# A change to a kernel

A Trainium2 kernel in Tile. Each change is traced through the code before it is run; then its result is given, and at the end why.

## The inputs

From the reference program:

~~~python
D_MODEL = 1024
BATCH = 1
SEQ = 512
DEPTH = 2
EXPAND = 2
MIX_WIDTH = EXPAND * D_MODEL
GMLP_WIDTH = MIX_WIDTH // 2
GMLP_GROUPS = 4
GMLP_GROUP_DIM = GMLP_WIDTH // GMLP_GROUPS
GMLP_CHUNK = 128
ATTN_WIDTH = MIX_WIDTH // 2
HEAD_DIM = 128
N_Q_HEADS = ATTN_WIDTH // HEAD_DIM
N_KV_HEADS = 2
GQA_GROUP = N_Q_HEADS // N_KV_HEADS
KV_WIDTH = N_KV_HEADS * HEAD_DIM
WINDOW = 128
ATTN_BLOCK = 128
HGRN_WIDTH = MIX_WIDTH
HGRN_HEAD_DIM = 128
HGRN_HEADS = HGRN_WIDTH // HGRN_HEAD_DIM
HGRN_CHUNK = 64
EPS = 1e-6
N_EVEN = (DEPTH + 1) // 2
N_ODD = DEPTH // 2
EVEN_SPLITS = [GMLP_WIDTH, GMLP_WIDTH, GMLP_WIDTH, ATTN_WIDTH, KV_WIDTH, KV_WIDTH, ATTN_WIDTH]
ODD_SPLITS = [HGRN_WIDTH] * 5
IN_EVEN = sum(EVEN_SPLITS)
IN_ODD = sum(ODD_SPLITS)
kernel_name = "hybrid_gmlp_swa_hgrn2_encoder"
F32 = jnp.float32
_first_inputs = setup_inputs
_narrow_inputs = setup_inputs
~~~

The reference program's inputs, by name, type and shape:

~~~text
x: float32 [1, 512, 1024]
norm_g_even: float32 [1, 1024]
w_in_even: float32 [1, 1024, 5632]
gmlp_ln_g: float32 [1, 1024]
gmlp_ln_b: float32 [1, 1024]
gmlp_w_s: float32 [1, 4, 128, 128]
gmlp_b_s: float32 [1, 4, 128]
attn_sink: float32 [1, 8]
w_out_even: float32 [1, 2048, 1024]
norm_g_odd: float32 [1, 1024]
w_in_odd: float32 [1, 1024, 10240]
hgrn_gamma_fwd: float32 [2, 2048]
hgrn_gamma_bwd: float32 [2, 2048]
hgrn_head_norm_g: float32 [1, 2048]
w_out_odd: float32 [1, 2048, 1024]
final_norm_g: float32 [1024]
~~~

## The kernel

This version passes the check below.

~~~python
from collections import deque
from contextlib import ExitStack
import concourse.bass as bass
import concourse.tile as tile
from concourse import mybir
from concourse.bass import ts
from concourse.masks import make_identity
from concourse._compat import with_exitstack
F32 = mybir.dt.float32
F32R = mybir.dt.float32r
BF16 = mybir.dt.bfloat16
I32 = mybir.dt.int32
AF = mybir.ActivationFunctionType
ALU = mybir.AluOpType
AX = mybir.AxisListType
P = 128
S = 512
NT = 4
D = 1024
KT = 8
EPS = 1e-6
HEADS = 16
NQ = 8
SCALE = 128 ** -0.5
FAR = 1e30
SLOT = 8
class Weights:
    def __init__(self, tc, pool, dma_ahead, split_ahead, raw_bufs, bufs):
        self.tc, self.nc, self.pool = tc, tc.nc, pool
        self.dma_ahead, self.split_ahead = dma_ahead, split_ahead
        self.raw_bufs, self.bufs = raw_bufs, bufs
        self.src, self.raw, self.ready = [], {}, {}
        self.n_dma = self.n_split = self.n_used = 0
    def add(self, ap):
        self.src.append(ap)
    def _dma(self):
        ap = self.src[self.n_dma]
        t = self.pool.tile(list(ap.shape), F32, tag="wraw", name="wraw", bufs=self.raw_bufs)
        self.nc.sync.dma_start(out=t, in_=ap)
        self.raw[self.n_dma] = t
        self.n_dma += 1
    def _split(self):
        i = self.n_split
        raw = self.raw.pop(i)
        hi = self.pool.tile(list(raw.shape), F32R, tag="whi", name="whi", bufs=self.bufs)
        lo = self.pool.tile(list(raw.shape), F32R, tag="wlo", name="wlo", bufs=self.bufs)
        self.nc.scalar.copy(hi, raw)
        self.nc.vector.tensor_tensor(out=lo, in0=raw, in1=hi.bitcast(F32), op=ALU.subtract)
        self.ready[i] = (hi, lo)
        self.n_split += 1
    def ahead(self, extra=0):
        n = len(self.src)
        while self.n_dma < min(n, self.n_used + self.dma_ahead + extra):
            self._dma()
        while self.n_split < min(n, self.n_used + self.split_ahead + extra):
            self._split()
    def take(self):
        self.n_used += 1
        self.ahead()
        return self.ready.pop(self.n_used - 1)
@with_exitstack
def tile_encoder(ctx, tc, x, nge, wie, lng, lnb, ws, bs, sink, woe, ngo, wio, gaf, gab, hng, woo, fng, out):
    nc = tc.nc
    x = x[0]
    out = out[0]
    wie, woe, wio, woo = wie[0], woe[0], wio[0], woo[0]
    cp = ctx.enter_context(tc.tile_pool(name="const", bufs=1))
    wp = ctx.enter_context(tc.tile_pool(name="weights", bufs=1))
    act = ctx.enter_context(tc.tile_pool(name="acts", bufs=1))
    pm = ctx.enter_context(tc.tile_pool(name="pm", bufs=4, space=bass.MemoryType.PSUM))
    pq = ctx.enter_context(tc.tile_pool(name="pq", bufs=4, space=bass.MemoryType.PSUM))
    def mm_bank():
        return pm.tile([P, 512], F32, tag="mm", name="mm")
    def sm_bank():
        return pq.tile([P, 512], F32, tag="sm", name="sm")
    W = Weights(tc, wp, dma_ahead=7, split_ahead=3, raw_bufs=4, bufs=4)
    OU, OV, OZA, OQ, OKV, OZB = 0, 1024, 2048, 3072, 4096, 4608
    def cols(w, c0, n):
        return w[:, c0:c0 + n].rearrange("(k p) n -> p k n", p=P)
    def add_tcols(w, c0):
        W.add(cols(w, c0, P))
    def add_nat(w, c0):
        for j in range(4):
            W.add(cols(w[2 * j * P:(2 * j + 2) * P], c0, 512))
    def add_out(w, k0, nk=4):
        for nh in range(2):
            for j in range(nk // 2):
                r0 = (k0 + 2 * j) * P
                W.add(cols(w[r0:r0 + 2 * P], nh * 512, 512))
    xs = []
    for t in range(NT):
        xt = act.tile([P, D], F32, tag=f"x{t}", name=f"x{t}")
        nc.sync.dma_start(out=xt, in_=x[ts(t, P), :])
        xs.append(xt)
    def bcast_row(pool, row, n, tag):
        t = pool.tile([P, n], F32, tag=tag, name=tag)
        nc.gpsimd.dma_start(out=t, in_=row.partition_broadcast(P))
        return t
    gain = bcast_row(cp, nge[0], D, "gain")
    ident = cp.tile([P, P], F32, tag="ident", name="ident")
    make_identity(nc, ident)
    mhalf = cp.tile([P, 4], F32, tag="mhalf", name="mhalf")
    nc.gpsimd.memset(mhalf, -0.5)
    small = ctx.enter_context(tc.tile_pool(name="small", bufs=4))
    def rstd_of(ss, n, scale, name):
        v = small.tile([P, n], F32, tag=name + "v", name=name + "v")
        nc.vector.tensor_scalar(out=v, in0=ss, scalar1=scale, scalar2=EPS, op0=ALU.mult, op1=ALU.add)
        r = small.tile([P, n], F32, tag=name + "r", name=name + "r")
        nc.gpsimd.tensor_tensor(out=r, in0=v, in1=mhalf[:, :n], op=ALU.pow)
        return r
    hhi = act.tile([P, KT, S], F32R, tag="hhi", name="hhi")
    hlo = act.tile([P, KT, S], F32R, tag="hlo", name="hlo")
    def norm_tile(xt, g, pool, tag="h"):
        h = pool.tile([P, D], F32, tag=tag, name="h", bufs=1)
        ss = small.tile([P, 1], F32, tag="ss", name="ss")
        nc.scalar.activation(h, xt, AF.Square, accum_out=ss)
        r = rstd_of(ss, 1, 1.0 / D, "nr")
        nc.vector.scalar_tensor_tensor(out=h, in0=xt, scalar=r, in1=g, op0=ALU.mult, op1=ALU.mult)
        return h
    def norm_to_hT(t, g, pool):
        h = norm_tile(xs[t], g, pool)
        for kq in range(2):
            ps = sm_bank()
            for j in range(4):
                nc.tensor.transpose(ps[:, ts(j, P)], h[:, ts(4 * kq + j, P)], ident)
            pv = ps.rearrange("p (j t) -> p j t", j=4)
            hv = hhi[:, 4 * kq:4 * kq + 4, ts(t, P)]
            nc.scalar.copy(hv, pv)
            nc.vector.tensor_tensor(out=hlo[:, 4 * kq:4 * kq + 4, ts(t, P)], in0=pv, in1=hv.bitcast(F32), op=ALU.subtract)
    side, waiting = [], deque()
    count = [0]
    def tick():
        while waiting and len(side) < 3:
            side.append([waiting.popleft(), 1])
        for job in list(side):
            job[1] -= 1
            if job[1] <= 0:
                try:
                    job[1] = next(job[0])
                except StopIteration:
                    side.remove(job)
    def spawn(gen, delay=1):
        if len(side) < 3:
            side.append([gen, delay])
        else:
            waiting.append(gen)
    def tick_until(cond):
        while not cond():
            assert side or waiting
            tick()
    def mm3(ps, ops):
        n = len(ops)
        for i, (l, r) in enumerate(ops):
            nc.tensor.matmul(ps, lhsT=l, rhs=r, start=(i == 0), stop=(i == n - 1))
            count[0] += 1
            if count[0] % SLOT == 0:
                tick()
    def t_block():
        whi, wlo = W.take()
        ps = mm_bank()
        ops = []
        for k in range(KT):
            ops += [(whi[:, k], hhi[:, k]), (whi[:, k], hlo[:, k]), (wlo[:, k], hhi[:, k])]
        mm3(ps, ops)
        return ps
    def nat_blocks(evac):
        pieces = [W.take() for _ in range(4)]
        for t in range(NT):
            ps = mm_bank()
            ops = []
            for k in range(KT):
                whi, wlo = pieces[k // 2]
                a, b = hhi[:, k, ts(t, P)], hlo[:, k, ts(t, P)]
                ops += [(a, whi[:, k % 2]), (a, wlo[:, k % 2]), (b, whi[:, k % 2])]
            mm3(ps, ops)
            evac(t, ps)
    def out_blocks(acat, done=None):
        nk = len(acat)
        if done is None:
            order = [(nh, t) for nh in range(2) for t in range(NT)]
        else:
            order = [(nh, t) for t in range(NT) for nh in range(2)]
        pieces = {}
        for nh, t in order:
            if nh not in pieces:
                pieces[nh] = [W.take() for _ in range(nk // 2)]
            ps = mm_bank()
            ops = []
            for k in range(nk):
                ahi, alo = acat[k]
                whi, wlo = pieces[nh][k // 2]
                a, b = ahi[:, ts(t, P)], alo[:, ts(t, P)]
                ops += [(a, whi[:, k % 2]), (a, wlo[:, k % 2]), (b, whi[:, k % 2])]
            mm3(ps, ops)
            xv = xs[t][:, ts(nh, 512)]
            nc.vector.tensor_tensor(out=xv, in0=ps, in1=xv, op=ALU.add)
            if done is not None and nh == 1:
                done(t)
    def split_act(pool, src, bufs):
        ahi = pool.tile([P, S], F32R, tag="ahi", name="ahi", bufs=bufs)
        alo = pool.tile([P, S], F32R, tag="alo", name="alo", bufs=bufs)
        nc.scalar.copy(ahi, src)
        nc.vector.tensor_tensor(out=alo, in0=src, in1=ahi.bitcast(F32), op=ALU.subtract)
        return ahi, alo
    add_nat(wie, OKV)
    add_nat(wie, OV)
    add_nat(wie, OV + 512)
    plan0 = [("head", h) for h in range(6)] + [("out", 8)] + [("head", 6), ("head", 7), ("gate", 0), ("gate", 1), ("out", 12)]
    plan0 += [("gate", c) for c in range(2, 8)] + [("out", 0), ("out", 4)]
    for kind, i in plan0:
        if kind == "head":
            add_tcols(wie, OQ + i * P)
            add_tcols(wie, OZB + i * P)
        elif kind == "gate":
            add_tcols(wie, OZA + i * P)
            add_tcols(wie, OU + i * P)
        else:
            add_out(woe, i)
    HW = 2048
    OQ1, OF1, OB1, OI1, OZ1 = 0, HW, 2 * HW, 3 * HW, 4 * HW
    for J in range(4):
        add_nat(wio, OI1 + J * 512)
        add_nat(wio, OZ1 + J * 512)
        if J:
            add_out(woo, 4 * (J - 1), 2 if J == 3 else 4)
        for h in range(4 * J, 4 * J + 4):
            add_tcols(wio, OQ1 + h * P)
            add_tcols(wio, OF1 + h * P)
            add_tcols(wio, OB1 + h * P)
    for k0 in (10, 12, 14):
        add_out(woo, k0, 2)
    with ExitStack() as c0:
        l0 = c0.enter_context(tc.tile_pool(name="l0", bufs=1, reuse_waits="tile"))
        lngb = bcast_row(l0, lng[0], D, "lngb")
        lnbb = bcast_row(l0, lnb[0], D, "lnbb")
        bsb = bcast_row(l0, bs[0].rearrange("g t -> (g t)"), 512, "bsb")
        sinkb = bcast_row(l0, sink[0], NQ, "sinkb")
        wsn = l0.tile([P, 4, P], F32, tag="wsn", name="wsn")
        nc.gpsimd.dma_start(out=wsn, in_=ws[0].rearrange("g t s -> t g s"))
        dist = l0.tile([P, 384], F32, tag="dist", name="dist")
        nc.gpsimd.iota(dist, pattern=[[1, 384]], base=-128, channel_multiplier=-1,
                       allow_small_or_imprecise_dtypes=True)
        ndist = l0.tile([P, 384], F32, tag="mxd", name="ndist", bufs=2)
        nc.vector.tensor_scalar(out=ndist, in0=dist, scalar1=-1.0, scalar2=None, op0=ALU.mult)
        nc.vector.tensor_tensor(out=dist, in0=dist, in1=ndist, op=ALU.max)
        nc.gpsimd.affine_select(out=dist, in_=dist, pattern=[[1, 384]], compare_op=ALU.is_ge,
                                fill=FAR, base=0, channel_multiplier=-1)
        nc.gpsimd.affine_select(out=dist, in_=dist, pattern=[[-1, 384]], compare_op=ALU.is_ge,
                                fill=FAR, base=256, channel_multiplier=1)
        W.ahead(1)
        for t in range(NT):
            norm_to_hT(t, gain, l0)
        wsT = l0.tile([P, 4, P], F32, tag="wsT", name="wsT")
        def prep_ws():
            ps = sm_bank()
            for g in range(4):
                nc.tensor.transpose(ps[:, ts(g, P)], wsn[:, g], ident)
            nc.scalar.copy(wsT.rearrange("p g t -> p (g t)"), ps)
        kT = l0.tile([P, 2, S], F32, tag="kT", name="kT")
        vn_kv = l0.tile([P, NT, 256], F32, tag="vkv", name="vkv")
        def evac_kv(t, ps):
            kn = l0.tile([P, 256], F32, tag="kn", name="kn", bufs=2)
            nc.scalar.copy(kn, ps[:, :256])
            nc.vector.tensor_copy(vn_kv[:, t], ps[:, 256:])
            pt = sm_bank()
            for j in range(2):
                nc.tensor.transpose(pt[:, ts(j, P)], kn[:, ts(j, P)], ident)
            nc.vector.tensor_copy(kT[:, :, ts(t, P)], pt[:, :256].rearrange("p (j t) -> p j t", j=2))
        nat_blocks(evac_kv)
        prep_ws()
        va = [l0.tile([P, D], F32, tag=f"va{t}", name=f"va{t}") for t in range(NT)]
        st = [l0.tile([P, 2, 6], F32, tag=f"st{t}", name=f"st{t}") for t in range(NT)]
        def evac_va(nh):
            def f(t, ps):
                nc.scalar.copy(va[t][:, ts(nh, 512)], ps)
                nc.vector.bn_stats(out=st[t][:, nh], in_=ps)
                if nh == 1:
                    mv = small.tile([P, 2], F32, tag="mv", name="mv")
                    nc.vector.bn_aggr(out=mv, in_=st[t])
                    r = rstd_of(mv[:, 1:2], 1, 1.0, "ln")
                    nc.vector.tensor_scalar(out=va[t], in0=va[t], scalar1=mv[:, 0:1], scalar2=r,
                                            op0=ALU.subtract, op1=ALU.mult)
                    nc.vector.tensor_tensor(out=va[t], in0=va[t], in1=lngb, op=ALU.mult)
                    nc.gpsimd.tensor_tensor(out=va[t], in0=va[t], in1=lnbb, op=ALU.add)
            return f
        nat_blocks(evac_va(0))
        nat_blocks(evac_va(1))
        acat = {}
        KEYS = {0: (0, 2), 1: (0, 3), 2: (1, 4), 3: (2, 4)}
        def attention(h, qT, zs):
            kv = h // 4
            pr = l0.tile([P, NT, 384], F32, tag="pr", name="pr", bufs=2)
            mx = small.tile([P, NT], F32, tag="mx", name="mx")
            banks = {}
            for n in range(NT):
                k0, k1 = KEYS[n]
                w = (k1 - k0) * P
                c0_ = (k0 - n + 1) * P
                if n in (0, 1, 2):
                    bank = sm_bank()
                    pv = bank[:, :w]
                    if n == 0:
                        banks[0] = bank
                else:
                    pv = banks[0][:, 256:512]
                nc.tensor.matmul(pv, lhsT=qT[:, ts(n, P)], rhs=kT[:, kv, k0 * P:k1 * P], start=True, stop=True)
                sv = pr[:, n, :w]
                nc.vector.scalar_tensor_tensor(out=sv, in0=dist[:, c0_:c0_ + w], scalar=-(2.0 ** -(h + 1)), in1=pv,
                                               op0=ALU.mult, op1=ALU.add)
                nc.vector.tensor_reduce(out=mx[:, n:n + 1], in_=sv, axis=AX.X, op=ALU.max)
            nm = small.tile([P, NT], F32, tag="nm", name="nm")
            nc.vector.tensor_scalar(out=nm, in0=mx, scalar1=sinkb[:, h:h + 1], scalar2=-1.0, op0=ALU.max, op1=ALU.mult)
            se = small.tile([P, NT], F32, tag="se", name="se")
            nc.scalar.activation(se, nm, AF.Exp, bias=sinkb[:, h:h + 1])
            sm = small.tile([P, NT], F32, tag="smx", name="smx")
            for n in range(NT):
                k0, k1 = KEYS[n]
                sv = pr[:, n, :(k1 - k0) * P]
                nc.scalar.activation(sv, sv, AF.Exp, bias=nm[:, n:n + 1], accum_out=sm[:, n:n + 1])
            nc.vector.tensor_tensor(out=sm, in0=sm, in1=se, op=ALU.add)
            rd = small.tile([P, NT], F32, tag="rd", name="rd")
            nc.vector.reciprocal(rd, sm)
            for n in range(NT):
                k0, k1 = KEYS[n]
                sv = pr[:, n, :(k1 - k0) * P]
                nc.vector.tensor_scalar(out=sv, in0=sv, scalar1=rd[:, n:n + 1], scalar2=None, op0=ALU.mult)
            yield 5
            pT = l0.tile([P, NT, 384], F32, tag="pT", name="pT", bufs=1)
            for j in range(NT):
                n0, n1 = KEYS[j]
                ps = sm_bank()
                for n in range(n0, n1):
                    nc.tensor.transpose(ps[:, ts(n - n0, P)], pr[:, n, ts(j - KEYS[n][0], P)], ident)
                w = (n1 - n0) * P
                if j % 2:
                    nc.scalar.copy(pT[:, j, :w], ps[:, :w])
                else:
                    nc.vector.tensor_copy(pT[:, j, :w], ps[:, :w])
                if j == 1:
                    yield 1
            yield 1
            po = sm_bank()
            for j in range(NT):
                n0, n1 = KEYS[j]
                nc.tensor.matmul(po[:, n0 * P:n1 * P], lhsT=vn_kv[:, j, ts(kv, P)], rhs=pT[:, j, :(n1 - n0) * P],
                                 start=(j == 0), stop=(j == NT - 1), skip_group_check=True)
            nc.vector.tensor_tensor(out=zs, in0=po, in1=zs, op=ALU.mult)
            acat[8 + h] = split_act(l0, zs, 6)
        def silu_from(ps, pool, tag, bufs, dt=F32):
            z = pool.tile([P, S], F32, tag=tag, name=tag, bufs=bufs)
            nc.scalar.activation(z, ps, AF.Sigmoid)
            nc.vector.tensor_tensor(out=z, in0=ps, in1=z, op=ALU.mult)
            return z
        def head(h):
            ps = t_block()
            qT = l0.tile([P, S], F32, tag="qT", name="qT", bufs=2)
            nc.scalar.activation(qT, ps, AF.Copy, scale=SCALE)
            ps = t_block()
            zs = silu_from(ps, l0, "zb", 2)
            spawn(attention(h, qT, zs))
        def mixer(c, zs):
            g = c // 2
            ps = sm_bank()
            for n in range(NT):
                nc.tensor.matmul(ps[:, ts(n, P)], lhsT=va[n][:, ts(c, P)], rhs=wsT[:, g], start=True, stop=True)
            mxd = l0.tile([P, NT, P], F32, tag="mxd", name="mxd", bufs=2)
            nc.vector.tensor_tensor(out=mxd, in0=ps.rearrange("p (n t) -> p n t", n=NT),
                                    in1=bsb[:, ts(g, P)].unsqueeze(1).broadcast_to([P, NT, P]), op=ALU.add)
            mv = mxd.rearrange("p n t -> p (n t)")
            nc.gpsimd.tensor_tensor(out=zs, in0=zs, in1=mv, op=ALU.mult)
            acat[c] = split_act(l0, zs, 6)
            yield 1
        def gate(c):
            ps = t_block()
            zs = silu_from(ps, l0, "za", 2)
            ps = t_block()
            nc.vector.tensor_tensor(out=zs, in0=ps, in1=zs, op=ALU.mult)
            spawn(mixer(c, zs))
        gain1 = None
        for kind, i in plan0:
            if kind == "head":
                head(i)
            elif kind == "gate":
                gate(i)
            else:
                tick_until(lambda: all(k in acat for k in range(i, i + 4)))
                done = None
                if i == 4:
                    gain1 = bcast_row(l0, ngo[0], D, "lngb")
                    done = lambda t: norm_to_hT(t, gain1, l0)
                out_blocks([acat[k] for k in range(i, i + 4)], done)
    l1 = ctx.enter_context(tc.tile_pool(name="l1", bufs=1, reuse_waits="tile"))
    rows = l1.tile([80, P], F32, tag="rows", name="rows")
    for d, gsrc in enumerate((gaf, gab)):
        nc.gpsimd.dma_start(out=rows[32 * d:32 * d + 32], in_=gsrc.rearrange("l (h d) -> (l h) d", d=P))
    nc.gpsimd.dma_start(out=rows[64:80], in_=hng[0].rearrange("(h d) -> h d", d=P))
    gm = l1.tile([P, 80], F32, tag="gm", name="gm")
    pt = sm_bank()
    nc.tensor.transpose(pt[:, :80], rows, ident[:80, :80])
    nc.vector.tensor_copy(gm, pt[:, :80])
    hg = gm[:, 64:80]
    gv = gm[:, :64].rearrange("p (d l h) -> p d l h", d=2, l=2)
    mx = l1.tile([P, 2, 1, HEADS], F32, tag="gmx", name="gmx")
    nc.vector.tensor_tensor(out=mx, in0=gv[:, :, 0:1], in1=gv[:, :, 1:2], op=ALU.max)
    nc.vector.tensor_tensor(out=gv, in0=gv, in1=mx.broadcast_to([P, 2, 2, HEADS]), op=ALU.subtract)
    nc.scalar.activation(gm[:, :64], gm[:, :64], AF.Exp)
    nc.vector.tensor_tensor(out=mx, in0=gv[:, :, 0:1], in1=gv[:, :, 1:2], op=ALU.add)
    nc.vector.reciprocal(mx, mx)
    nc.vector.tensor_tensor(out=gv, in0=gv, in1=mx.broadcast_to([P, 2, 2, HEADS]), op=ALU.mult)
    lb = l1.tile([P, 2, 1, HEADS], F32, tag="lb", name="lb")
    oml = l1.tile([P, 2, 1, HEADS], F32, tag="oml", name="oml")
    noml = l1.tile([P, 2, 1, HEADS], F32, tag="noml", name="noml")
    nc.vector.tensor_tensor(out=lb, in0=gv[:, :, 0:1], in1=gv[:, :, 1:2], op=ALU.add)
    nc.vector.tensor_tensor(out=lb, in0=lb, in1=gv[:, :, 0:1], op=ALU.subtract)
    nc.vector.tensor_scalar(out=oml, in0=lb, scalar1=-1.0, scalar2=1.0, op0=ALU.mult, op1=ALU.add)
    nc.vector.tensor_scalar(out=noml, in0=lb, scalar1=1.0, scalar2=-1.0, op0=ALU.mult, op1=ALU.add)
    reset = l1.tile([P, 16, 65], BF16, tag="reset", name="reset")
    nc.gpsimd.memset(reset, 1.0)
    nc.gpsimd.memset(reset[:, :, 0:1], 0.0)
    H = P // 2
    mk = l1.tile([P, P], F32, tag="mk", name="mk")
    mx_ = l1.tile([P, H], F32, tag="mkx", name="mkx")
    nc.gpsimd.memset(mk, 1.0)
    nc.gpsimd.memset(mx_, 1.0)
    for m, w, lo_, sgn, base in ((mk, P, 0, 1, 0), (mk, P, H, -1, H), (mx_, H, 0, -1, 0), (mx_, H, H, 1, 0)):
        v = m[lo_:lo_ + H]
        nc.gpsimd.affine_select(out=v, in_=v, pattern=[[sgn, w]], compare_op=ALU.is_ge, fill=0.0, base=base,
                                channel_multiplier=-sgn)
    mkb = mk.unsqueeze(1).broadcast_to([P, 2, P])
    mxb = mx_.unsqueeze(1).broadcast_to([P, 2, H])
    acat1 = {}
    def hgrn(h, sq, sg, iv, zv):
        hl = h % 4
        hs = ts(hl, P)
        c = l1.tile([P, 2, 8, 65], F32, tag="c", name="c", bufs=2)
        nc.gpsimd.memset(c[:, :, :, 0:1], 0.0)
        for d in range(2):
            nc.scalar.activation(c[:, d, :, 1:65], sg[:, d].rearrange("p (n t) -> p n t", t=64), AF.Ln,
                                 scale=oml[:, d, 0, h:h + 1], bias=lb[:, d, 0, h:h + 1])
        for d in range(2):
            nc.vector.tensor_scalar(out=sg[:, d], in0=sg[:, d], scalar1=noml[:, d, 0, h:h + 1],
                                    scalar2=oml[:, d, 0, h:h + 1], op0=ALU.mult, op1=ALU.add)
        cf = c.rearrange("p d n t -> p (d n t)")
        nc.vector.tensor_tensor_scan(out=cf, data0=reset.rearrange("p n t -> p (n t)"), data1=cf, initial=0.0,
                                     op0=ALU.mult, op1=ALU.add)
        tt = small.tile([P, 2, 8, 1], F32, tag="tt", name="tt", bufs=2)
        nc.vector.tensor_copy(tt, c[:, :, :, 64:65])
        nc.vector.tensor_tensor(out=c[:, :, 0::2], in0=c[:, :, 0::2], in1=tt[:, :, 0::2].broadcast_to([P, 2, 4, 65]),
                                op=ALU.subtract)
        en = l1.tile([P, 2, 8, 65], F32, tag="en", name="en", bufs=1)
        enf = en.rearrange("p d n t -> p (d n t)")
        nc.scalar.activation(enf, cf, AF.Exp, scale=-1.0)
        nc.scalar.activation(cf, cf, AF.Exp)
        tf = tt.rearrange("p d n o -> p (d n o)")
        nc.scalar.activation(tf, tf, AF.Exp)
        v8 = lambda a: a.rearrange("p (n t) -> p n t", t=64)
        qf, qb, kf, kb = sq[:, 0], sq[:, 1], sg[:, 0], sg[:, 1]
        nc.vector.tensor_tensor(out=v8(kf), in0=v8(kf), in1=en[:, 0, :, 1:65], op=ALU.mult)
        nc.gpsimd.tensor_tensor(out=v8(qb), in0=v8(qf), in1=en[:, 1, :, 0:64], op=ALU.mult)
        nc.vector.tensor_tensor(out=v8(kb), in0=v8(kb), in1=c[:, 1, :, 0:64], op=ALU.mult)
        nc.gpsimd.tensor_tensor(out=v8(qf), in0=v8(qf), in1=c[:, 0, :, 1:65], op=ALU.mult)
        yield 7
        ck = lambda ap, n: ap[:, ts(n, P)]
        asum = l1.tile([P, NT, P], F32, tag="asum", name="asum", bufs=1)
        ax = l1.tile([P, NT, H], F32, tag="ax", name="ax", bufs=1)
        for b in range(2):
            ps = sm_bank()
            for j in range(2):
                n = 2 * b + j
                lo_, mid, hi_, o = n * P, n * P + H, n * P + P, 192 * j
                nc.tensor.matmul(ps[:H, o:o + P], lhsT=kf[:, lo_:mid], rhs=qf[:, lo_:hi_], start=True, stop=True)
                nc.tensor.matmul(ps[H:, o:o + P], lhsT=kb[:, mid:hi_], rhs=qb[:, lo_:hi_], start=True, stop=True)
                nc.tensor.matmul(ps[:H, o + P:o + 192], lhsT=kb[:, lo_:mid], rhs=qb[:, lo_:mid], start=True, stop=True)
                nc.tensor.matmul(ps[H:, o + P:o + 192], lhsT=kf[:, mid:hi_], rhs=qf[:, mid:hi_], start=True, stop=True)
            pv = ps[:, :384].rearrange("p (n t) -> p n t", n=2)
            nc.vector.tensor_tensor(out=ax[:, 2 * b:2 * b + 2], in0=pv[:, :, P:], in1=mxb, op=ALU.mult)
            nc.vector.tensor_tensor(out=asum[:, 2 * b:2 * b + 2], in0=pv[:, :, :P], in1=mkb, op=ALU.mult)
        for lo_ in (0, H):
            av = asum[lo_:lo_ + H, :, lo_:lo_ + H]
            nc.gpsimd.tensor_tensor(out=av, in0=av, in1=ax[lo_:lo_ + H], op=ALU.add)
        kn = l1.tile([P, 3, 2, P], F32, tag="kn1", name="kn1", bufs=1)
        for b in range(2):
            nj = 2 if b == 0 else 1
            ps = sm_bank()
            for j in range(nj):
                nc.tensor.transpose(ps[:, ts(2 * j, P)], ck(kf, 2 * b + j), ident)
                nc.tensor.transpose(ps[:, ts(2 * j + 1, P)], ck(kb, 3 - 2 * b - j), ident)
            nc.scalar.copy(kn[:, 2 * b:2 * b + nj].rearrange("p j d t -> p (j d t)"), ps[:, :nj * 256])
        yield 1
        pk = []
        for b in range(2):
            nj = 2 if b == 0 else 1
            ps = sm_bank()
            for j in range(nj):
                for d in range(2):
                    jj = 2 * b + j
                    n = jj if d == 0 else 3 - jj
                    nc.tensor.matmul(ps[:, ts(2 * j + d, P)], lhsT=kn[:, jj, d], rhs=iv[:, n, hs], start=True, stop=True)
            pk += [ps[:, j * 256:(j + 1) * 256].rearrange("p (d v) -> p d v", d=2) for j in range(nj)]
        yield 1
        u = l1.tile([P, 3, 2, P], F32, tag="u", name="u", bufs=1)
        for j in range(3):
            src = pk[j]
            if j:
                src = u[:, j]
                nc.vector.tensor_tensor(out=src, in0=pk[j], in1=u[:, j - 1], op=ALU.add)
            for d in range(2):
                m = 2 * (j if d == 0 else 2 - j)
                nc.vector.tensor_scalar(out=u[:, j, d], in0=src[:, d], scalar1=tt[:, d, m + 1], scalar2=tt[:, d, m + 2],
                                        op0=ALU.mult, op1=ALU.mult)
        po = sm_bank()
        for n in range(NT):
            nc.tensor.matmul(po[:, ts(n, P)], lhsT=asum[:, n], rhs=iv[:, n, hs], start=(n == 0), stop=False,
                             skip_group_check=True)
        yield 1
        for j in range(3):
            nc.tensor.matmul(po[:, ts(j + 1, P)], lhsT=ck(qf, j + 1), rhs=u[:, j, 0], start=False, stop=False,
                             skip_group_check=True)
            nc.tensor.matmul(po[:, ts(2 - j, P)], lhsT=ck(qb, 2 - j), rhs=u[:, j, 1], start=False, stop=(j == 2),
                             skip_group_check=True)
        yield 1
        o2 = l1.tile([P, NT, P], F32, tag="o2", name="o2", bufs=1)
        pov = po.rearrange("p (n v) -> p n v", n=NT)
        nc.scalar.activation(o2.rearrange("p n v -> p (n v)"), po, AF.Square)
        ss = small.tile([P, NT], F32, tag="hss", name="hss")
        nc.vector.tensor_reduce(out=ss, in_=o2, axis=AX.X, op=ALU.add)
        r = rstd_of(ss, NT, 1.0 / P, "hr")
        nc.vector.tensor_tensor(out=o2, in0=pov, in1=r.unsqueeze(2).broadcast_to([P, NT, P]), op=ALU.mult)
        nc.gpsimd.tensor_tensor(out=o2, in0=o2, in1=zv[:, :, hs], op=ALU.mult)
        yield 3
        ps = sm_bank()
        for n in range(NT):
            nc.tensor.transpose(ps[:, ts(n, P)], o2[:, n], ident)
        ahi = l1.tile([P, S], F32R, tag="ahi", name="ahi", bufs=6)
        alo = l1.tile([P, S], F32R, tag="alo", name="alo", bufs=6)
        nc.scalar.activation(ahi, ps, AF.Copy, scale=hg[:, h:h + 1])
        nc.vector.scalar_tensor_tensor(out=alo, in0=ps, scalar=hg[:, h:h + 1], in1=ahi.bitcast(F32),
                                       op0=ALU.mult, op1=ALU.subtract)
        acat1[h] = (ahi, alo)
        yield 1
    for J in range(4):
        iv = l1.tile([P, NT, 512], F32, tag="iv", name="iv", bufs=2)
        zv = l1.tile([P, NT, 512], F32, tag="zv", name="zv", bufs=2)
        def evac_i(t, ps):
            nc.scalar.copy(iv[:, t], ps)
        def evac_z(t, ps):
            nc.scalar.activation(zv[:, t], ps, AF.Sigmoid)
            nc.vector.tensor_tensor(out=zv[:, t], in0=ps, in1=zv[:, t], op=ALU.mult)
        nat_blocks(evac_i)
        nat_blocks(evac_z)
        if J:
            n = 2 if J == 3 else 4
            tick_until(lambda: 4 * (J - 1) + n - 1 in acat1)
            out_blocks([acat1[4 * (J - 1) + k] for k in range(n)])
        for h in range(4 * J, 4 * J + 4):
            sq = l1.tile([P, 2, S], F32, tag="sq", name="sq", bufs=2)
            sg = l1.tile([P, 2, S], F32, tag="sg", name="sg", bufs=2)
            ps = t_block()
            nc.scalar.activation(sq[:, 0], ps, AF.Sigmoid)
            nc.vector.tensor_tensor(out=sq[:, 0], in0=ps, in1=sq[:, 0], op=ALU.mult)
            for d in range(2):
                ps = t_block()
                nc.scalar.activation(sg[:, d], ps, AF.Sigmoid)
            spawn(hgrn(h, sq, sg, iv, zv))
    gain2 = bcast_row(cp, fng, D, "gain")
    def finish(t):
        y = norm_tile(xs[t], gain2, l1, "en")
        nc.sync.dma_start(out=out[ts(t, P), :], in_=y)
    for k0 in (10, 12, 14):
        tick_until(lambda: k0 + 1 in acat1)
        out_blocks([acat1[k0], acat1[k0 + 1]], finish if k0 == 14 else None)
_INS = ['x', 'norm_g_even', 'w_in_even', 'gmlp_ln_g', 'gmlp_ln_b', 'gmlp_w_s', 'gmlp_b_s', 'attn_sink',
        'w_out_even', 'norm_g_odd', 'w_in_odd', 'hgrn_gamma_fwd', 'hgrn_gamma_bwd', 'hgrn_head_norm_g',
        'w_out_odd', 'final_norm_g']
_OUTS = [((1, 512, 1024), 'float32')]
def kernel(**inputs):
    import numpy as _np
    import concourse.bacc as _bacc
    import concourse.tile as _tile
    from concourse import mybir as _mybir
    from concourse.bass_utils import run_bass_kernel_spmd as _run
    nc = _bacc.Bacc("TRN2", target_bir_lowering=False, num_devices=1)
    arrays, args = {}, []
    for name in _INS:
        a = _np.ascontiguousarray(inputs[name])
        arrays[f"in_{name}_dram"] = a
        args.append(nc.dram_tensor(f"in_{name}_dram", a.shape, _mybir.dt.from_np(a.dtype), kind="ExternalInput").ap())
    for i, (shape, dtype) in enumerate(_OUTS):
        dt = _mybir.dt.from_np(_np.dtype(dtype))
        args.append(nc.dram_tensor(f"out_{i}_dram", shape, dt, kind="ExternalOutput").ap())
    with _tile.TileContext(nc) as tc:
        tile_encoder(tc, *args)
    r = _run(nc, [arrays], core_ids=[0])
    got = tuple(r.results[0][f"out_{i}_dram"] for i in range(len(_OUTS)))
    return got[0]
~~~

## The check

Each version is built for the chip and then run in the instruction-level simulator with its race detector on. The run must end, and the outputs must be finite and agree with the reference within bounds. A version can fail by a data race, a semaphore race, a deadlock, NaN or inf, wrong values, a read of memory that it has not written, or a refusal by the build. The simulator fills memory that was never written with NaN and refuses most reads of bytes that still belong to an earlier tile. Tile gives a tile its slot at its first write; tiles of one tag take their slots in the order in which the code first writes them, while other ready work may be reordered; a deadlock over slots is found when the kernel is built.

## Change 1, to the kernel above

~~~diff
--- before.py
+++ after.py
@@ -48,11 +48,17 @@
         self.nc.vector.tensor_tensor(out=lo, in0=raw, in1=hi.bitcast(F32), op=ALU.subtract)
         self.ready[i] = (hi, lo)
         self.n_split += 1
-    def ahead(self, extra=0):
+    def dma(self, n):
+        for _ in range(n):
+            self._dma()
+    def split(self, n):
+        for _ in range(n):
+            self._split()
+    def ahead(self):
         n = len(self.src)
-        while self.n_dma < min(n, self.n_used + self.dma_ahead + extra):
+        while self.n_dma < min(n, self.n_used + self.dma_ahead):
             self._dma()
-        while self.n_split < min(n, self.n_used + self.split_ahead + extra):
+        while self.n_split < min(n, self.n_used + self.split_ahead):
             self._split()
     def take(self):
         self.n_used += 1
@@ -87,39 +93,39 @@
             for j in range(nk // 2):
                 r0 = (k0 + 2 * j) * P
                 W.add(cols(w[r0:r0 + 2 * P], nh * 512, 512))
-    xs = []
-    for t in range(NT):
-        xt = act.tile([P, D], F32, tag=f"x{t}", name=f"x{t}")
-        nc.sync.dma_start(out=xt, in_=x[ts(t, P), :])
-        xs.append(xt)
-    def bcast_row(pool, row, n, tag):
-        t = pool.tile([P, n], F32, tag=tag, name=tag)
-        nc.gpsimd.dma_start(out=t, in_=row.partition_broadcast(P))
-        return t
-    gain = bcast_row(cp, nge[0], D, "gain")
+    xs = [act.tile([P, D], F32, tag=f"x{t}", name=f"x{t}") for t in range(NT)]
+    def load_x(t):
+        nc.sync.dma_start(out=xs[t], in_=x[ts(t, P), :])
+    small = ctx.enter_context(tc.tile_pool(name="small", bufs=4))
     ident = cp.tile([P, P], F32, tag="ident", name="ident")
-    make_identity(nc, ident)
+    ones = cp.tile([1, P], F32, tag="ones", name="ones")
     mhalf = cp.tile([P, 4], F32, tag="mhalf", name="mhalf")
-    nc.gpsimd.memset(mhalf, -0.5)
-    small = ctx.enter_context(tc.tile_pool(name="small", bufs=4))
+    def spread(row, n):
+        ps = sm_bank()
+        nc.tensor.matmul(ps[:, :n], lhsT=ones, rhs=row, start=True, stop=True)
+        return ps[:, :n]
     def rstd_of(ss, n, scale, name):
         v = small.tile([P, n], F32, tag=name + "v", name=name + "v")
         nc.vector.tensor_scalar(out=v, in0=ss, scalar1=scale, scalar2=EPS, op0=ALU.mult, op1=ALU.add)
+        return inv_sqrt(v, n, name)
+    def inv_sqrt(v, n, name):
         r = small.tile([P, n], F32, tag=name + "r", name=name + "r")
         nc.gpsimd.tensor_tensor(out=r, in0=v, in1=mhalf[:, :n], op=ALU.pow)
         return r
     hhi = act.tile([P, KT, S], F32R, tag="hhi", name="hhi")
     hlo = act.tile([P, KT, S], F32R, tag="hlo", name="hlo")
-    def norm_tile(xt, g, pool, tag="h"):
-        h = pool.tile([P, D], F32, tag=tag, name="h", bufs=1)
-        ss = small.tile([P, 1], F32, tag="ss", name="ss")
-        nc.scalar.activation(h, xt, AF.Square, accum_out=ss)
-        r = rstd_of(ss, 1, 1.0 / D, "nr")
-        nc.vector.scalar_tensor_tensor(out=h, in0=xt, scalar=r, in1=g, op0=ALU.mult, op1=ALU.mult)
-        return h
-    def norm_to_hT(t, g, pool):
-        h = norm_tile(xs[t], g, pool)
+    halves = [slice(0, 512), slice(512, 1024)]
+    def square_half(t, nh, ss, scratch):
+        nc.scalar.activation(scratch[:, :512], xs[t][:, halves[nh]], AF.Square, scale=1.0 / 32, accum_out=ss[:, nh:nh + 1])
+    def rstd_halves(ss, name):
+        v = small.tile([P, 1], F32, tag=name + "v", name=name + "v")
+        nc.vector.tensor_scalar(out=v, in0=ss[:, 0:1], scalar1=ss[:, 1:2], scalar2=EPS, op0=ALU.add, op1=ALU.add)
+        return inv_sqrt(v, 1, name)
+    def norm_to_hT(t, g, h, ss):
+        r = rstd_halves(ss, "nr")
         for kq in range(2):
+            cs = halves[kq]
+            nc.vector.scalar_tensor_tensor(out=h[:, cs], in0=xs[t][:, cs], scalar=r, in1=g[kq], op0=ALU.mult, op1=ALU.mult)
             ps = sm_bank()
             for j in range(4):
                 nc.tensor.transpose(ps[:, ts(j, P)], h[:, ts(4 * kq + j, P)], ident)
@@ -194,8 +200,8 @@
             mm3(ps, ops)
             xv = xs[t][:, ts(nh, 512)]
             nc.vector.tensor_tensor(out=xv, in0=ps, in1=xv, op=ALU.add)
-            if done is not None and nh == 1:
-                done(t)
+            if done is not None:
+                done(t, nh)
     def split_act(pool, src, bufs):
         ahi = pool.tile([P, S], F32R, tag="ahi", name="ahi", bufs=bufs)
         alo = pool.tile([P, S], F32R, tag="alo", name="alo", bufs=bufs)
@@ -231,25 +237,56 @@
         add_out(woo, k0, 2)
     with ExitStack() as c0:
         l0 = c0.enter_context(tc.tile_pool(name="l0", bufs=1, reuse_waits="tile"))
-        lngb = bcast_row(l0, lng[0], D, "lngb")
-        lnbb = bcast_row(l0, lnb[0], D, "lnbb")
-        bsb = bcast_row(l0, bs[0].rearrange("g t -> (g t)"), 512, "bsb")
-        sinkb = bcast_row(l0, sink[0], NQ, "sinkb")
-        wsn = l0.tile([P, 4, P], F32, tag="wsn", name="wsn")
-        nc.gpsimd.dma_start(out=wsn, in_=ws[0].rearrange("g t s -> t g s"))
+        def h_tile():
+            return l0.tile([P, D], F32, tag="pr", name="h", bufs=2)
+        load_x(0)
+        nc.gpsimd.memset(ones, 1.0)
+        nc.gpsimd.memset(mhalf, -0.5)
+        make_identity(nc, ident)
+        grow = l0.tile([1, D], F32, tag="mxd", name="grow", bufs=2)
+        nc.scalar.dma_start(out=grow, in_=nge)
+        W.dma(2)
+        load_x(1)
+        W.dma(2)
+        load_x(2)
+        load_x(3)
+        gps = [spread(grow[:, cs], 512) for cs in halves]
+        for t in range(NT):
+            ss = small.tile([P, 2], F32, tag="ss", name="ss")
+            h = h_tile()
+            for nh in range(2):
+                square_half(t, nh, ss, h)
+            norm_to_hT(t, gps, h, ss)
+            if t < 2:
+                W.split(2)
+        rows = l0.tile([1, 2 * D + 512], F32, tag="pT", name="rows")
+        nc.scalar.dma_start(out=rows[:, :D], in_=lng)
+        nc.scalar.dma_start(out=rows[:, D:2 * D], in_=lnb)
+        nc.scalar.dma_start(out=rows[:, 2 * D:], in_=bs.rearrange("o g t -> o (g t)"))
+        srow = l0.tile([1, NQ], F32, tag="srow", name="srow")
+        nc.scalar.dma_start(out=srow, in_=sink)
+        wsn = l0.tile([P, 4, P], F32, tag="mxd", name="wsn", bufs=2)
+        nc.scalar.dma_start(out=wsn, in_=ws[0].rearrange("g t s -> t g s"))
+        lngb = l0.tile([P, D], F32, tag="lngb", name="lngb")
+        lnbb = l0.tile([P, D], F32, tag="lnbb", name="lnbb")
+        bsb = l0.tile([P, 512], F32, tag="bsb", name="bsb")
+        sinkb = l0.tile([P, NQ], F32, tag="sinkb", name="sinkb")
         dist = l0.tile([P, 384], F32, tag="dist", name="dist")
-        nc.gpsimd.iota(dist, pattern=[[1, 384]], base=-128, channel_multiplier=-1,
-                       allow_small_or_imprecise_dtypes=True)
-        ndist = l0.tile([P, 384], F32, tag="mxd", name="ndist", bufs=2)
-        nc.vector.tensor_scalar(out=ndist, in0=dist, scalar1=-1.0, scalar2=None, op0=ALU.mult)
-        nc.vector.tensor_tensor(out=dist, in0=dist, in1=ndist, op=ALU.max)
-        nc.gpsimd.affine_select(out=dist, in_=dist, pattern=[[1, 384]], compare_op=ALU.is_ge,
-                                fill=FAR, base=0, channel_multiplier=-1)
-        nc.gpsimd.affine_select(out=dist, in_=dist, pattern=[[-1, 384]], compare_op=ALU.is_ge,
-                                fill=FAR, base=256, channel_multiplier=1)
-        W.ahead(1)
-        for t in range(NT):
-            norm_to_hT(t, gain, l0)
+        def prep_rows():
+            for nh, cs in enumerate(halves):
+                nc.scalar.copy(lngb[:, cs], spread(rows[:, cs], 512))
+                nc.scalar.copy(lnbb[:, cs], spread(rows[:, D + 512 * nh:D + 512 * nh + 512], 512))
+            nc.scalar.copy(bsb, spread(rows[:, 2 * D:], 512))
+            nc.scalar.copy(sinkb, spread(srow, NQ))
+            nc.gpsimd.iota(dist, pattern=[[1, 384]], base=-128, channel_multiplier=-1,
+                           allow_small_or_imprecise_dtypes=True)
+            ndist = l0.tile([P, 384], F32, tag="mxd", name="ndist", bufs=2)
+            nc.vector.tensor_scalar(out=ndist, in0=dist, scalar1=-1.0, scalar2=None, op0=ALU.mult)
+            nc.vector.tensor_tensor(out=dist, in0=dist, in1=ndist, op=ALU.max)
+            nc.gpsimd.affine_select(out=dist, in_=dist, pattern=[[1, 384]], compare_op=ALU.is_ge,
+                                    fill=FAR, base=0, channel_multiplier=-1)
+            nc.gpsimd.affine_select(out=dist, in_=dist, pattern=[[-1, 384]], compare_op=ALU.is_ge,
+                                    fill=FAR, base=256, channel_multiplier=1)
         wsT = l0.tile([P, 4, P], F32, tag="wsT", name="wsT")
         def prep_ws():
             ps = sm_bank()
@@ -268,6 +305,7 @@
             nc.vector.tensor_copy(kT[:, :, ts(t, P)], pt[:, :256].rearrange("p (j t) -> p j t", j=2))
         nat_blocks(evac_kv)
         prep_ws()
+        prep_rows()
         va = [l0.tile([P, D], F32, tag=f"va{t}", name=f"va{t}") for t in range(NT)]
         st = [l0.tile([P, 2, 6], F32, tag=f"st{t}", name=f"st{t}") for t in range(NT)]
         def evac_va(nh):
@@ -386,8 +424,20 @@
                 tick_until(lambda: all(k in acat for k in range(i, i + 4)))
                 done = None
                 if i == 4:
-                    gain1 = bcast_row(l0, ngo[0], D, "lngb")
-                    done = lambda t: norm_to_hT(t, gain1, l0)
+                    g1row = l0.tile([1, D], F32, tag="pT", name="g1row")
+                    nc.sync.dma_start(out=g1row, in_=ngo)
+                    gain1 = l0.tile([P, D], F32, tag="lngb", name="gain1")
+                    for cs in halves:
+                        nc.scalar.copy(gain1[:, cs], spread(g1row[:, cs], 512))
+                    g1 = [gain1[:, cs] for cs in halves]
+                    sst, ht = {}, {}
+                    def done(t, nh):
+                        if nh == 0:
+                            sst[t] = small.tile([P, 2], F32, tag="ss", name="ss")
+                            ht[t] = h_tile()
+                        square_half(t, nh, sst[t], ht[t])
+                        if nh == 1:
+                            norm_to_hT(t, g1, ht[t], sst[t])
                 out_blocks([acat[k] for k in range(i, i + 4)], done)
     l1 = ctx.enter_context(tc.tile_pool(name="l1", bufs=1, reuse_waits="tile"))
     rows = l1.tile([80, P], F32, tag="rows", name="rows")
@@ -562,10 +612,23 @@
                 ps = t_block()
                 nc.scalar.activation(sg[:, d], ps, AF.Sigmoid)
             spawn(hgrn(h, sq, sg, iv, zv))
-    gain2 = bcast_row(cp, fng, D, "gain")
-    def finish(t):
-        y = norm_tile(xs[t], gain2, l1, "en")
-        nc.sync.dma_start(out=out[ts(t, P), :], in_=y)
+    g2row = l1.tile([1, D], F32, tag="rows2", name="g2row")
+    nc.sync.dma_start(out=g2row, in_=fng.unsqueeze(0))
+    gain2 = l1.tile([P, D], F32, tag="en", name="gain2")
+    for cs in halves:
+        nc.scalar.copy(gain2[:, cs], spread(g2row[:, cs], 512))
+    sst = {}
+    def finish(t, nh):
+        if nh == 0:
+            sst[t] = small.tile([P, 2], F32, tag="ss", name="ss")
+        junk = l1.tile([P, 512], F32, tag="o2", name="junk", bufs=1)
+        square_half(t, nh, sst[t], junk)
+        if nh == 1:
+            r = rstd_halves(sst[t], "nr")
+            for cs in halves:
+                xv = xs[t][:, cs]
+                nc.vector.scalar_tensor_tensor(out=xv, in0=xv, scalar=r, in1=gain2[:, cs], op0=ALU.mult, op1=ALU.mult)
+                nc.sync.dma_start(out=out[ts(t, P), cs], in_=xv)
     for k0 in (10, 12, 14):
         tick_until(lambda: k0 + 1 in acat1)
         out_blocks([acat1[k0], acat1[k0 + 1]], finish if k0 == 14 else None)
~~~

### Trace

1. The hunks in order.
 - `Weights`: adds `dma(n)` and `split(n)`; `ahead` loses `extra`.
 - Setup: x loads become `load_x`; `gain` in `const` goes; `ones` [1,128] and `spread` (K=1 matmul into an `sm` bank) arrive.
 - Norm: squares by halves into `ss` [P,2]; gain read per half.
 - `out_blocks`: `done(t, nh)` runs after each half.
 - l0 prologue: `grow` and `wsn` on tag `mxd`, `rows` on `pT`, `h` on `pr`; DMAs on the scalar queue; `prep_rows` after `prep_ws`.
 - `i == 4`: `g1row` on `pT`, `gain1` on `lngb`, `ht` on `pr`.
 - Tail: `g2row` on `rows2`, `gain2` on `en`, `junk` on `o2`; `finish` scales `xs` in place.

2. Weight counts. `W.dma(2)` twice gives n_dma=4 and fills the four raw slots; `W.split(2)` after t=0 and t=1 gives n_split=4 and fills four `whi`/`wlo` slots. First `take`: n_used=1, DMAs 4 to 7 go into raw slots freed by splits 0 to 3, and the split bound 4 is already met. Second `take`: DMA 8 is written ahead of split 4 and needs a raw slot. Does that block? Split 4 reads raw 4, which is already loaded, and takes the slot of piece 0 after its matmuls; none of this depends on DMA 8. The first four takes happen before the first block's matmuls, but matmuls need only pieces 0 to 3, all split. It closes.

3. PSUM in the prologue. `gps` holds two of the four `sm` banks until t=3. Each `norm_to_hT` asks for two more, released by `nc.scalar.copy(hv, pv)` and the `hlo` subtraction. Would bank five land on a held `gps`? Slots come from a free pool, so the freed transpose bank serves. `scalar_tensor_tensor` has `xs` in SBUF and `g[kq]` in PSUM: one PSUM tensor input, within VectorE's limit according to the Trainium skill's PSUM page. `square_half` writes `h[:, :512]` twice; the second half of `h` is written by the multiply before transposes 4 to 7 read it.

4. Arithmetic. Scale 1/32 squared is 1/1024, so ss0+ss1 is the mean square, and `tensor_scalar` adds ss1 and EPS. Equal to the old `ss/D + EPS`. The values hold.

5. Initial writers. `ones`, `mhalf` and `ident` are written by gpsimd before `spread`. `grow`, `srow` and `rows` columns 0:1024, 1024:2048 and 2048:2560 are all filled by DMAs from [1,1024], [1,1024] and [1,512] sources. `prep_rows` reads the name `rows`; the later rebinding to the [80,P] tile comes after the call. `lngb`, `lnbb`, `bsb`, `sinkb` and `dist` are written by `prep_rows` before `evac_va` and `attention`.

6. Tag order in l0. `mxd` (2 slots): `grow`, `wsn`, `ndist`, then mixers; `ndist` takes the slot of `grow`, dead after its spreads. `pT` (1 slot): `rows`, dead after `prep_rows`, then the attention tiles, then `g1row`. `plan0` has `("out", 12)` before `("out", 4)`, so `acat[8..15]` exist and every attention generator is past its `pT` and `pr` use. `gain1` replaces `lngb`, last read in `evac_va(1)`. No cycle.

7. Space. l0 in bytes: 4096+4096+2048+64+1536 for rows and dist, `mxd` 8192, `wsT` 2048, `kT` and `vkv` 8192, `kn` 2048, `va` 16384, `st` 256, `pr` 12288, `pT` 10240 (now set by `rows`), `ahi`/`alo` 24576, `qT`/`zb`/`za` 12288: 108352. Weights 49152, acts 49152, const about 1056, small about 1920 make 209632, under about 208 KiB. It fits.

8. The tail. `en` is declared in `hgrn` as `en = l1.tile([P, 2, 8, 65], F32, tag="en", name="en", bufs=1)`. The new `gain2 = l1.tile([P, D], F32, tag="en", name="gain2")` is first written by the two `nc.scalar.copy(gain2[:, cs], ...)` lines, right after the J loop. Have all sixteen `hgrn` generators emitted their `en` by then? Ticks happen only in `mm3` (every 8 matmuls) and `tick_until`. Head 15's three `t_block` calls come before its `spawn(hgrn(h, sq, sg, iv, zv))`, and nothing between that spawn and the copies ticks: `spread` calls `nc.tensor.matmul` directly. `spawn` only appends the generator to `side` or `waiting`; no `next` is called. So head 15's body has not begun, whatever the others have done.

9. Consequence on tag `en`. In code order: `en` of earlier heads, `gain2`, then `en` of head 15, emitted during the `tick_until` or `out_blocks` of the k0 loop. The tag has one slot. Head 15's first `en` write, `nc.scalar.activation(enf, cf, AF.Exp, scale=-1.0)`, therefore needs `gain2` released. `gain2` is last read in `finish(3, 1)`, and `finish` is passed only at `k0 == 14`, whose `out_blocks` multiplies `acat1[14]` and `acat1[15]` into `xs`. `acat1[15]` comes from head 15's o2, asum and kf, and kf is multiplied by `en[:, 0, :, 1:65]`. Thus head 15's `en` waits for `gain2`, `gain2` waits for `finish`, and `finish` waits for head 15's `en`. Reordering cannot help, since tiles of one tag are first written in code order.

10. Could `gain2` be released before `finish`? Its release depends on all its accessors, and `finish` reads `gain2[:, cs]` for every t. The earlier version took `en` only inside `finish` itself, after head 15, with the gain kept in `const`. The cycle stands.

11. Remaining tail places. `junk` on `o2` is first written after head 15's `o2`, since `finish` follows `acat1[15]`; `g2row` has its own tag; the in-place `xs` scaling precedes its store. None adds a fault.

12. Ranking. The single-slot cycle on `en` is certain on every schedule and is met when slots are assigned, before any execution. The forecast is a deadlock found in the build.

Verdict before the run: it deadlocks (chance of passing: 3 in 100).

### Result

The version deadlocked.

~~~text
DeadlockException: Deadlock detected!
Tile en_7592 (needed by I-7593, InstActivation from kernel.py::502) is waiting for a slot of tag 'en' (without tag= or offset=, a tile's tag is its name) of pool 'l1' (bufs=1); all of that tag's slots are held by gain2_7546.
Tile mm_7892 (needed by I-7893, InstMatmult from kernel.py::160) is waiting for a slot of tag 'mm' (without tag= or offset=, a tile's tag is its name) of pool 'pm' (bufs=4); all of that tag's slots are held by mm_7834, mm_7845, mm_7863, mm_7874.
If the tiles on a line above must be live at the same time, raise bufs= for their tag or give some of them another tag.
  line 654, in kernel: with _tile.TileContext(nc) as tc:
~~~

## Trying a fix

Steps 8 to 10 found this: en_7592 is head 15's `en`, and gain2_7546 holds that tag's only slot. The four held banks and mm_7892 fit the k0=14 blocks, which wait for `acat1[15]`. A repair must give `gain2` a slot outside tag `en`.

~~~diff
--- before.py
+++ after.py
@@ -615,5 +615,5 @@
     g2row = l1.tile([1, D], F32, tag="rows2", name="g2row")
     nc.sync.dma_start(out=g2row, in_=fng.unsqueeze(0))
-    gain2 = l1.tile([P, D], F32, tag="en", name="gain2")
+    gain2 = l1.tile([P, D], F32, tag="gain2", name="gain2")
     for cs in halves:
         nc.scalar.copy(gain2[:, cs], spread(g2row[:, cs], 512))
~~~

With its own tag, `gain2` no longer stands before head 15's `en`, so `acat1[15]` can form and the `mm` banks drain. The new 4096 bytes take l1 from 105760 to 109856; with 101280 elsewhere that is 211136, under about 208 KiB and equal to the passing version's count with l0. What remains is a fault in values or a race that the failed build hid. Chance of passing: 91 in 100.

The patched version passed the check.

The run confirms that a tag of its own for `gain2` ends the deadlock, and that values and races pass in the simulator; it was not run on a chip. The byte totals are counted, not tested. The patch cures the fault. It gives up 4096 bytes: l1 now exceeds l0. The try's sentence that a repair must give `gain2` a slot outside tag `en` was too strict. Two other repairs keep the tag, both untested: write `gain2` after the `tick_until` of `k0 == 14`, or raise `bufs` of `en` to 2, as the message offers.

## Why change 1 failed

The deciding rule, which the message bears out: one tag's tiles take slots in the code order of their first writes, and a slot stays held until its tile's accessors finish. The check's terms give the order. Before the change the gain was in `const`, and `norm_tile` took `en` only inside `finish`, after head 15's `en`.

On a chip. The build stops while the instructions are being ordered, so no program exists and nothing reaches a chip.

The trace in hindsight. The forecast was right. Step 8 decided it by showing that nothing ticks between head 15's spawn and the `gain2` copies, and step 9 closed the cycle.

Recounted, the l0 sum of 108352, the l1 sum of 105760 and the total of 209632 hold for the failing version. The result settles step 10's question whether `gain2` could be released early: it could not. The patched version supports the closures in steps 2 to 6 and step 7's finding that l0 fits, since it leaves those lines alone. Its l1, at 109856, is now the larger of the two, and it fits as well.

To carry over. When a tile is moved onto a tag, list the tiles of that tag whose first write comes later in code order, those of generators that have not yet reached that write included. If its last use waits for one of them and the tag can have no free slot for that one until then, the build deadlocks.
